# Final RMS norm of the block: row-factor computation, gain scaling and output stage after the last feed-forward products

A Trainium2 kernel in Tile, reviewed for correctness before it was run.

## The reference

~~~python
import math
import jax, jax.numpy as jnp
from jax import lax
import numpy as np
D_MODEL = 1024
BATCH = 1
SEQ = 512
DEPTH = 1
EPS = 1e-6
NEG_BIG = -1e30
LB_FLOOR = 1e-20
A_HEADS = 4
A_HEAD_DIM = 64
A_KV_LATENT = 128
IDX_HEADS = 4
IDX_DIM = 64
MAX_TOPK = 256
Q_BLOCK = 128
N_BUCKETS = 32
MAX_DISTANCE = 128
B_HEADS = 4
B_DK = 64
B_DV = 64
B_GATE_RANK = 16
B_GATE_TAU = 16.0
C_WIDTH = 256
C_BLOCKS = 4
C_CONV = 4
C_EXP = 8.0
D_HEADS = 4
D_DK = 64
D_DV = 64
CHUNK = 64
N_BRANCH = 4
D_FF = 4 * D_MODEL
IN_SPLITS = (
    A_HEADS * A_HEAD_DIM, A_KV_LATENT, IDX_HEADS * IDX_DIM, IDX_DIM, IDX_HEADS,
    B_HEADS * B_DK, B_HEADS * B_DK, B_HEADS * B_DV, B_GATE_RANK, B_HEADS * B_DV,
    C_WIDTH, C_WIDTH,
    D_HEADS * D_DK, D_HEADS * D_DK, D_HEADS * D_DV, D_HEADS * D_DV,
)
IN_COLS = sum(IN_SPLITS)
kernel_name = 'hybrid_dsa_gla_rglru_hgrn2_block'
def rms_norm(x, g):
    xf = x.astype(jnp.float32)
    y = xf * lax.rsqrt(jnp.mean(xf * xf, axis=-1, keepdims=True) + EPS)
    return (y * g.astype(jnp.float32)).astype(x.dtype)
def split_heads(t, n):
    return t.reshape(t.shape[0], t.shape[1], n, -1)
def t5_bucket(dist):
    n = jnp.maximum(dist, 0)
    max_exact = N_BUCKETS // 2
    nf = jnp.maximum(n, max_exact).astype(jnp.float32)
    large = max_exact + (jnp.log(nf / max_exact) / math.log(MAX_DISTANCE / max_exact)
                         * (N_BUCKETS - max_exact)).astype(jnp.int32)
    large = jnp.minimum(large, N_BUCKETS - 1)
    return jnp.where(n < max_exact, n, large)
def dsa_sparse_attention(q, c_kv, iq, ik, iw, w_uk, w_uv, rel_bias):
    Bsz, T = q.shape[0], q.shape[1]
    topk = min(MAX_TOPK, T // 4)
    n_blk = T // Q_BLOCK
    q_lat = jnp.einsum('bthd,hdc->bthc', q, w_uk) * (A_HEAD_DIM ** -0.5)
    iw = iw * (IDX_HEADS ** -0.5 * IDX_DIM ** -0.5)
    key_pos = jnp.arange(T, dtype=jnp.int32)
    b_idx = jnp.arange(Bsz)[:, None, None]
    def to_blocks(a):
        return jnp.swapaxes(a.reshape(Bsz, n_blk, Q_BLOCK, *a.shape[2:]), 0, 1)
    def one_block(blk):
        ql, iqb, iwb, qpos = blk
        rel = jax.nn.relu(jnp.einsum('bqhd,bsd->bqhs', iqb, ik))
        score = jnp.einsum('bqhs,bqh->bqs', rel, iwb).astype(jnp.float32)
        score = jnp.where((key_pos[None, :] <= qpos[:, None])[None], score, NEG_BIG)
        _, idx = lax.top_k(score, topk)
        c_sel = c_kv[b_idx, idx]
        dist = qpos[None, :, None] - idx
        bias = jnp.swapaxes(rel_bias[t5_bucket(dist)], -1, -2).astype(jnp.float32)
        logits = jnp.einsum('bqhc,bqkc->bqhk', ql, c_sel).astype(jnp.float32) + bias
        logits = jnp.where((dist >= 0)[:, :, None, :], logits, NEG_BIG)
        p = jax.nn.softmax(logits, axis=-1).astype(c_sel.dtype)
        return jnp.einsum('bqhk,bqkc->bqhc', p, c_sel)
    o_lat = lax.map(one_block, (to_blocks(q_lat), to_blocks(iq), to_blocks(iw),
                                key_pos.reshape(n_blk, Q_BLOCK)))
    o_lat = jnp.swapaxes(o_lat, 0, 1).reshape(Bsz, T, A_HEADS, A_KV_LATENT)
    return jnp.einsum('bthc,hcd->bthd', o_lat, w_uv)
def chunked_gated_linear_attention(q, k, v, log_g):
    Bsz, T, H, dk = q.shape
    dv = v.shape[-1]
    n = T // CHUNK
    def to_chunks(a):
        return a.reshape(Bsz, n, CHUNK, H, a.shape[-1]).transpose(1, 0, 3, 2, 4)
    xs = (to_chunks(q), to_chunks(k), to_chunks(v), to_chunks(log_g.astype(jnp.float32)))
    causal = jnp.tril(jnp.ones((CHUNK, CHUNK), dtype=bool))[None, None, :, :, None]
    def step(S, inp):
        qi, ki, vi, gi = inp
        b = jnp.cumsum(gi, axis=2)
        b_last = b[:, :, -1, :]
        diff = b[:, :, :, None, :] - b[:, :, None, :, :]
        decay = jnp.where(causal, jnp.exp(jnp.where(causal, diff, 0.0)), 0.0)
        attn = jnp.einsum('bhid,bhjd,bhijd->bhij', qi, ki, decay)
        o = (jnp.einsum('bhij,bhjv->bhiv', attn, vi)
             + jnp.einsum('bhid,bhdv->bhiv', qi * jnp.exp(b), S))
        k_tail = ki * jnp.exp(b_last[:, :, None, :] - b)
        S_new = jnp.exp(b_last)[..., None] * S + jnp.einsum('bhjd,bhjv->bhdv', k_tail, vi)
        return S_new, o
    S0 = jnp.zeros((Bsz, H, dk, dv), jnp.float32)
    _, o = lax.scan(step, S0, xs)
    return o.transpose(1, 0, 3, 2, 4).reshape(Bsz, T, H, dv).astype(v.dtype)
def causal_depthwise_conv(x, w, b):
    T = x.shape[1]
    xp = jnp.pad(x, ((0, 0), (C_CONV - 1, 0), (0, 0)))
    y = xp[:, 0:T] * w[0]
    for j in range(1, C_CONV):
        y = y + xp[:, j:j + T] * w[j]
    return y + b
def block_diag_linear(x, w, b):
    xb = x.reshape(x.shape[0], x.shape[1], C_BLOCKS, -1)
    return jnp.einsum('btni,nij->btnj', xb, w).reshape(x.shape) + b
def rg_lru(x, w_a, b_a, w_x, b_x, lam):
    r = jax.nn.sigmoid(block_diag_linear(x, w_a, b_a)).astype(jnp.float32)
    i = jax.nn.sigmoid(block_diag_linear(x, w_x, b_x)).astype(jnp.float32)
    log_a = -C_EXP * r * jax.nn.softplus(-lam.astype(jnp.float32))
    a = jnp.exp(log_a)
    u = jnp.sqrt(jnp.maximum(-jnp.expm1(2.0 * log_a), 0.0)) * (i * x.astype(jnp.float32))
    def combine(c1, c2):
        a1, u1 = c1
        a2, u2 = c2
        return a1 * a2, a2 * u1 + u2
    _, h = lax.associative_scan(combine, (a, u), axis=1)
    return h.astype(x.dtype)
def setup_inputs(seed: int = 0) -> dict:
    key = jax.random.key(seed)
    ks = iter(jax.random.split(key, 40))
    f32 = jnp.float32
    L, D = DEPTH, D_MODEL
    bs = C_WIDTH // C_BLOCKS
    def nrm(shape, scale):
        return scale * jax.random.normal(next(ks), shape, f32)
    def gain(shape):
        return 1.0 + nrm(shape, 0.02)
    a_pow = jax.random.uniform(next(ks), (L, C_WIDTH), f32, 0.9, 0.999)
    a = a_pow ** (1.0 / C_EXP)
    lru_lambda = jnp.log(a) - jnp.log1p(-a)
    wa = A_HEADS * A_HEAD_DIM
    wb = B_HEADS * B_DV
    wd = D_HEADS * D_DV
    return {
        'x': nrm((BATCH, SEQ, D), 1.0),
        'norm1_g': gain((L, D)),
        'w_in': nrm((L, D, IN_COLS), D ** -0.5),
        'w_gate': nrm((L, D, N_BRANCH * D), D ** -0.5),
        'b_gate': nrm((L, N_BRANCH * D), 0.02),
        'kv_norm_g': gain((L, A_KV_LATENT)),
        'w_uk': nrm((L, A_HEADS, A_HEAD_DIM, A_KV_LATENT), A_HEAD_DIM ** -0.5),
        'w_uv': nrm((L, A_HEADS, A_KV_LATENT, A_HEAD_DIM), A_KV_LATENT ** -0.5),
        'rel_bias': nrm((N_BUCKETS, A_HEADS), 0.2),
        'w_gk2': nrm((L, B_GATE_RANK, B_HEADS * B_DK), B_GATE_RANK ** -0.5),
        'b_gk': nrm((L, B_HEADS * B_DK), 0.1),
        'gla_norm_g': gain((L, B_DV)),
        'conv_w': nrm((L, C_CONV, C_WIDTH), C_CONV ** -0.5),
        'conv_b': nrm((L, C_WIDTH), 0.02),
        'w_rg_a': nrm((L, C_BLOCKS, bs, bs), bs ** -0.5),
        'b_rg_a': nrm((L, C_WIDTH), 0.02),
        'w_rg_x': nrm((L, C_BLOCKS, bs, bs), bs ** -0.5),
        'b_rg_x': nrm((L, C_WIDTH), 0.02),
        'lru_lambda': lru_lambda,
        'lb_param': nrm((L, D_HEADS * D_DK), 0.1),
        'hgrn_norm_g': gain((L, D_DV)),
        'w_br_a': nrm((L, wa, D), wa ** -0.5),
        'w_br_b': nrm((L, wb, D), wb ** -0.5),
        'w_br_c': nrm((L, C_WIDTH, D), C_WIDTH ** -0.5),
        'w_br_d': nrm((L, wd, D), wd ** -0.5),
        'w_out': nrm((L, D, D), D ** -0.5),
        'norm2_g': gain((L, D)),
        'w_ff1': nrm((L, D, D_FF), D ** -0.5),
        'w_ff2': nrm((L, D_FF, D), D_FF ** -0.5),
        'final_norm_g': gain((D,)),
    }
def reference(x, norm1_g, w_in, w_gate, b_gate, kv_norm_g, w_uk, w_uv, rel_bias,
              w_gk2, b_gk, gla_norm_g, conv_w, conv_b, w_rg_a, b_rg_a, w_rg_x, b_rg_x,
              lru_lambda, lb_param, hgrn_norm_g, w_br_a, w_br_b, w_br_c, w_br_d,
              w_out, norm2_g, w_ff1, w_ff2, final_norm_g):
    Bsz, T, D = x.shape
    offsets = np.cumsum(IN_SPLITS)[:-1].tolist()
    lb_soft = jax.nn.softmax(lb_param.astype(jnp.float32), axis=0)
    lower_bounds = jnp.cumsum(lb_soft, axis=0) - lb_soft[0]
    for l in range(DEPTH):
        h = rms_norm(x, norm1_g[l])
        (a_q, a_ckv, a_iq, a_ik, a_iw,
         b_q, b_k, b_v, b_lr, b_r,
         c_x, c_y,
         d_q, d_f, d_i, d_g) = jnp.split(h @ w_in[l], offsets, axis=-1)
        y_a = dsa_sparse_attention(split_heads(a_q, A_HEADS), rms_norm(a_ckv, kv_norm_g[l]),
                                   split_heads(a_iq, IDX_HEADS), a_ik, a_iw,
                                   w_uk[l], w_uv[l], rel_bias).reshape(Bsz, T, -1)
        log_alpha = jax.nn.log_sigmoid((b_lr @ w_gk2[l] + b_gk[l]).astype(jnp.float32)) / B_GATE_TAU
        o_b = chunked_gated_linear_attention(split_heads(b_q, B_HEADS) * (B_DK ** -0.5),
                                             split_heads(b_k, B_HEADS), split_heads(b_v, B_HEADS),
                                             split_heads(log_alpha, B_HEADS))
        y_b = (rms_norm(o_b, gla_norm_g[l]) * jax.nn.silu(split_heads(b_r, B_HEADS))).reshape(Bsz, T, -1)
        xc = causal_depthwise_conv(c_x, conv_w[l], conv_b[l])
        y_c = rg_lru(xc, w_rg_a[l], b_rg_a[l], w_rg_x[l], b_rg_x[l], lru_lambda[l]) * jax.nn.gelu(c_y)
        lb = lower_bounds[l]
        log_f = jnp.logaddexp(jnp.log(jnp.maximum(lb, LB_FLOOR)),
                              jnp.log1p(-lb) + jax.nn.log_sigmoid(d_f.astype(jnp.float32)))
        o_d = chunked_gated_linear_attention(split_heads(jax.nn.silu(d_q), D_HEADS),
                                             split_heads(-jnp.expm1(log_f), D_HEADS),
                                             split_heads(d_i, D_HEADS), split_heads(log_f, D_HEADS))
        y_d = (rms_norm(o_d, hgrn_norm_g[l]) * jax.nn.silu(split_heads(d_g, D_HEADS))).reshape(Bsz, T, -1)
        gates = jax.nn.sigmoid(h @ w_gate[l] + b_gate[l]).reshape(Bsz, T, N_BRANCH, D)
        merged = (gates[:, :, 0] * (y_a @ w_br_a[l]) + gates[:, :, 1] * (y_b @ w_br_b[l])
                  + gates[:, :, 2] * (y_c @ w_br_c[l]) + gates[:, :, 3] * (y_d @ w_br_d[l]))
        x = x + merged @ w_out[l]
        h2 = rms_norm(x, norm2_g[l])
        x = x + jnp.square(jax.nn.relu(h2 @ w_ff1[l])) @ w_ff2[l]
    return rms_norm(x, final_norm_g)
_first_inputs = setup_inputs
def setup_inputs(seed=0):
    import zlib
    import numpy as np
    out = dict(_first_inputs(seed))
    spreads = {}
    factors = {'b_gate': 8.0,
     'kv_norm_g': 37.193,
     'rel_bias': 2.739,
     'b_gk': 4.112,
     'gla_norm_g': 199.654,
     'b_rg_a': 200.0,
     'b_rg_x': 200.0,
     'hgrn_norm_g': 187.227,
     'norm2_g': 14.878,
     'final_norm_g': 25.453,
     'conv_b': 64.0,
     'w_rg_a': 24.472,
     'lru_lambda': 30.272,
     'conv_w': 8.0,
     'w_rg_x': 8.0,
     'w_br_c': 8.0}
    for name, (base, spread) in spreads.items():
        noise = np.random.default_rng([zlib.crc32(name.encode()), seed]).standard_normal(out[name].shape)
        drawn = base * np.exp(spread * noise) if base else spread * noise
        out[name] = __import__('jax').numpy.asarray(drawn.astype(out[name].dtype))
    for name, factor in factors.items():
        out[name] = (out[name] * factor).astype(out[name].dtype)
    return out
_drawn_inputs = setup_inputs
def setup_inputs(seed=0):
    import zlib
    import numpy as np
    out = dict(_drawn_inputs(seed))
    spreads = {}
    factors = {'rel_bias': 16.766,
     'gla_norm_g': 16.307,
     'hgrn_norm_g': 16.313,
     'final_norm_g': 8.677,
     'kv_norm_g': 8.0,
     'norm2_g': 3.936}
    for name, (base, spread) in spreads.items():
        noise = np.random.default_rng([zlib.crc32(name.encode()), seed]).standard_normal(out[name].shape)
        drawn = base * np.exp(spread * noise) if base else spread * noise
        out[name] = __import__('jax').numpy.asarray(drawn.astype(out[name].dtype))
    for name, factor in factors.items():
        out[name] = (out[name] * factor).astype(out[name].dtype)
    return out
~~~

## The kernel before

This version passed the check below.

Parts that the change does not touch are left out, as marked.

~~~python
import math
from contextlib import ExitStack, contextmanager
import numpy as np
import concourse.bass as bass
import concourse.tile as tile
from concourse import mybir
F32 = mybir.dt.float32
FR = mybir.dt.float32r
U8 = mybir.dt.uint8
AF = mybir.ActivationFunctionType
OP = mybir.AluOpType
AX = mybir.AxisListType
T = 512
D = 1024
KT = D // 128
DFF = 4 * D
NH = 4
EPS = 1e-6
NEG = -1e30
SENT = -3e38
TOPK = min(256, T // 4)
LB_FLOOR = 1e-20
LN_SHIFT = 40
LEVELS = (32, 16, 8, 4, 2, 1)
TCARGS = {"schedule_with_timeline_sim": True}
NPM_BANKS, NA_BANKS, NG_BANKS = 3, 3, 2
AHEAD = 6
LAG = 3
PIECES = 2
LO0, LO1 = 5, 24
P0 = 4
WARM, WARMN = 10, 128
NZ, NY, NG = 13, 8, 2
PLACE = {"rg0": 212, "kup0": 421, "lg00": 440, "pT00": 521, "lg01": 569, "lg20": 827, "bkt0": 1126}
BANDS = {"dma": 0, "ev": 100000, "split": 200000, "norm": 250000, "C": 300000, "A": 400000, "D": 500000, "B": 600000, "left": 800000,
         "mm": 900000}
IN_SPLITS = (256, 128, 256, 64, 4, 256, 256, 256, 16, 256, 256, 256, 256, 256, 256, 256)
IN_NAMES = ("a_q", "a_ckv", "a_iq", "a_ik", "a_iw", "b_q", "b_k", "b_v", "b_lr", "b_r",
            "c_x", "c_y", "d_q", "d_f", "d_i", "d_g")
IN_OFF = dict(zip(IN_NAMES, np.concatenate([[0], np.cumsum(IN_SPLITS)[:-1]]).tolist()))
FF1 = [j * 16 + 2 * g + kk for g in range(8) for kk in range(2) for j in range(2)]
PRODS = (
# ... lines 43 to 50 left out
GATES = (2, 0, 3, 1)
# ... lines 52 to 69 left out
UNITS = unit_list()
UNIT_OF = {u: n for n, u in enumerate(UNITS)}
UNIT_AT = np.concatenate([[0], np.cumsum([128 * unit_width(u) for u in UNITS])]).tolist()
PV = {}
# ... lines 74 to 78 left out
NPV = _n
PM = {"wuk": 0, "wuv": 256, "rga": 512, "rgx": 768, "gk2": 1024}
NPM = 1280
NB = 383
NCN = 384
# ... lines 84 to 109 left out
def body(tc, xT, wts, pv_in, pm_in, relb, cn_in, cn2_in, mk_in, gf_in, outT, dbg=None):
    nc = tc.nc
    V, S, P, G, SY = nc.vector, nc.scalar, nc.tensor, nc.gpsimd, nc.sync
# ... lines 113 to 121 left out
    cst = es.enter_context(tc.tile_pool(name="cst", bufs=1))
    raws = es.enter_context(tc.tile_pool(name="raws", bufs=2))
    whl = es.enter_context(tc.tile_pool(name="whl", bufs=2 * PIECES))
    psm = es.enter_context(tc.tile_pool(name="psm", bufs=NPM_BANKS, space=bass.MemoryType.PSUM))
    psb = es.enter_context(tc.tile_pool(name="psb", bufs=1, space=bass.MemoryType.PSUM))
    dr = es.enter_context(tc.tile_pool(name="dr", bufs=1, space=bass.MemoryType.DRAM))
    def bank(name):
        return psb.tile([128, T], F32, tag="g", bufs=NG_BANKS, name=name)
    def abank(name):
        return psb.tile([128, T], F32, tag="a", bufs=NA_BANKS, name=name)
    def mbank(name):
        return psm.tile([128, T], F32, tag="m", name=name)
# ... lines 134 to 140 left out
    def next_unit(kind, nblk, parts=1, cuts=1):
# ... lines 142 to 146 left out
        raw = raws.tile([128, 1280], F32, tag="raw", name=f"raw{n}")
# ... lines 148 to 152 left out
    def split(n, raw, w, nblk, cuts=1):
# ... lines 154 to 156 left out
        for i in range(PIECES):
            hi = whl.tile([128, 1280 // PIECES], FR, tag="hi", name=f"hi{n}_{i}")
            lo = whl.tile([128, 1280 // PIECES], FR, tag="lo", name=f"lo{n}_{i}")
# ... lines 160 to 191 left out
    B = Branch
    persist = es.enter_context(tc.tile_pool(name="hn", bufs=1))
    zp = es.enter_context(tc.tile_pool(name="zp", bufs=1))
    early = ExitStack()
    ep = early.enter_context(tc.tile_pool(name="ep", bufs=1))
    def mk_alloc(pool, tag, bufs):
        def alloc(name, dt=F32):
            return pool.tile([128, T], dt, tag=tag, bufs=bufs, name=name)
# ... lines 200 to 202 left out
    with band("dma"):
        pv = cst.tile([128, NPV], F32, name="pv")
        SY.dma_start(pv, pv_in)
    def load_constants():
        cn = cst.tile([128, NCN], F32, name="cn")
        SY.dma_start(cn, cn_in)
        pm = cst.tile([128, NPM], F32, name="pm")
        SY.dma_start(pm, pm_in)
        rb = cst.tile([33, 4], F32, name="rb")
        SY.dma_start(rb, relb)
        b31 = cst.tile([128, 4], F32, name="b31")
        SY.dma_start(b31, bass.AP(tensor=relb.tensor, offset=relb.offset + 31 * 4, ap=[[0, 128], [1, 4]]))
        mk = cst.tile([128, len(LEVELS) * 128], U8, name="mk")
        nmk = len(LEVELS) * 64
        for j in range(2):
            mf = ep.tile([128, T], F32, name=f"mf{j}")
# ... lines 219 to 224 left out
    with band("split"):
        ones = cst.tile([128, 128], F32, name="ones")
        G.memset(ones, 1.0)
        seg = cst.tile([128, T], F32, tag="seg", bufs=1, name="seg")
# ... lines 229 to 232 left out
    with band("split"):
        ones_r = cst.tile([128, 128], FR, name="ones_r")
        V.tensor_copy(ones_r, ones)
        eps = cst.tile([128, 1], F32, name="eps")
        G.memset(eps, EPS)
        lead = cst.tile([128, 32], F32, name="lead")
        G.memset(lead, 0.0)
        G.memset(lead[:, 0:1], 1.0)
        sel = cst.tile([128, 2, 128], FR, name="sel")
# ... lines 242 to 248 left out
        for n in "bd":
            lone[n] = cst.tile([128, 2, 2, 4], F32, name=f"lone{n}")
            G.memset(lone[n], 0.0)
    def behind(later, earlier):
        for i in later:
            for e in earlier:
                tc.add_manual_dep(i.ins, e.ins.name, mybir.DependencyInfo(mybir.DependencyClass.NoSync,
# ... lines 256 to 267 left out
    rs_acts = []
    def rsqrt_newton(name, ps, scale, alloc, before=(), after=()):
        v, t, y = (alloc(name + n)[:, 0:ps.shape[-1]] for n in "vly")
        i1 = S.activation(t, ps, AF.Ln, scale=scale, bias=eps)
# ... lines 272 to 281 left out
    def load_x(k):
        x = ep.tile([128, T], F32, name=f"x{k}")
        hl2 = persist.tile([128, 2, T], FR, tag=f"p{k}", name=f"xh{k}")
# ... lines 285 to 293 left out
    Z = {}
# ... lines 295 to 320 left out
    bones = cst.tile([128, 128], FR, name="bones")
# ... lines 322 to 324 left out
    with band("norm"):
# ... lines 326 to 338 left out
        n1 = lambda name: zp.tile([128, T], F32, tag="rstd", bufs=1, name=name) if name == "n1y" else et(name)
        rstd = rsqrt_newton("n1", ps, 1.0 / D, n1)
        rst = cst.tile([128, 4], F32, name="rst")
# ... lines 342 to 366 left out
    ap_ = es.enter_context(tc.tile_pool(name="ap", bufs=1, reuse_waits="tile"))
    gp = es.enter_context(tc.tile_pool(name="gp", bufs=1, reuse_waits="tile"))
    yp = es.enter_context(tc.tile_pool(name="yp", bufs=1, reuse_waits="tile"))
    A_TAGS = {"sc": 2, "sn": 2, "L": 4, "pT": 4, "rel": 4, "kup0": 1, "kup1": 1, "vup0": 1, "vup1": 1}
    G_TAGS = {"b": 1, "eb": 1, "qe": 1, "dl": 1, "ktm": 1, "at0": 1, "at1": 1, "k": 1, "g": 1, "q": 1, "w": 5}
# ... lines 372 to 375 left out
    def yt(name, dt=F32):
        return yp.tile([128, T], dt, tag="y", bufs=NY, name=name)
    def gt_(tag, name, dt=F32):
        tag = {"wl": "w", "dd": "w", "nw": "w", "th": "w"}.get(tag, tag)
        return gp.tile([128, T], dt, tag=tag, bufs=G_TAGS[tag], name=name)
    B_ROLES = {"b": "kup0", "eb": "kup1", "qe": "vup0", "dl": "vup1", "ktm": "sc", "at0": "sc", "at1": "sn", "g": "sn",
               "wl": "rel", "dd": "L", "nw": "L", "th": "pT"}
    def bt_(role, name, dt=F32):
        return at_(B_ROLES[role])(name, dt)
    def in_tile(n, j, scale=1.0):
        ps = std_tile(("in", n, j), f"{n}{j}", xh, xl)
        with band("ev"):
# ... lines 388 to 391 left out
    SH = {}
    ix = {}
    with band("norm"):
        for n in ("iq0", "iq1", "ik"):
            h, l = zt(f"{n}h", FR), yp.tile([128, T], FR, tag="mg", bufs=KT, name=f"{n}l")
# ... lines 397 to 399 left out
    def branch_a():
        with band("A"):
# ... lines 402 to 407 left out
            rvd = dr.tile([4, NB], F32, name="rvd")
            SY.dma_start(rvd, rv)
            rvw = dr.tile([128, 4 * NB], F32, name="rvw")
            a = rvd[:, :]
            SY.dma_start(rvw, bass.AP(tensor=a.tensor, offset=a.offset, ap=[[0, 128], [1, 4 * NB]]))
            toep = cst.tile([128, NH, 256], F32, tag="toep", bufs=1, name="toep")
# ... lines 414 to 417 left out
            iwt = cst.tile([128, 16], F32, name="iwt")
# ... lines 419 to 448 left out
            def select(qt, sc):
                nk = (qt + 1) * 128
                for rnd in range(TOPK // 8):
                    m8 = cst.tile([128, 8], F32, tag="m8", bufs=2, name=f"m8_{qt}_{rnd}")
# ... lines 453 to 484 left out
            def attend(qt):
                nk = (qt + 1) * 128
                for j in range(2):
# ... lines 488 to 495 left out
                    for i, lg in enumerate(lgs):
                        h = 2 * j + i
                        L = at_("L")(f"L{qt}{h}")
                        nm = cst.tile([128, 1], F32, tag="nm", bufs=4, name=f"nm{qt}{h}")
# ... lines 500 to 509 left out
                        sm = cst.tile([128, 1], F32, tag="sm", bufs=4, name=f"sm{qt}{h}")
# ... lines 511 to 553 left out
    def branch_c():
        with band("C"):
            c = lambda n: cst.tile([128, 2], F32, name="c_" + n)
# ... lines 557 to 574 left out
            TAGS = [dict(xc="b", ta="eb", tx="qe", a="at0", a2="at1", th="dl", hs="ktm", y2="w"),
                    dict(xc="k", ta="g", tx="q", a="w", a2="w", th="w", hs="w", y2="w")]
            ct = lambda n, j: gt_(TAGS[j][n], f"{n}{j}")
            XC, TA, TX, E = [], [], [], []
# ... lines 579 to 645 left out
    def gla(pre, gt_, bank, F, q, k, g, sc, vtok, gn, r, out_h, out_l):
# ... lines 647 to 649 left out
        eb = gt_("eb", f"{pre}eb{F}")
        S.activation(eb, b, AF.Exp, scale=sc)
        qe = gt_("qe", f"{pre}qe{F}")
        V.tensor_mul(qe, q, eb)
        dl = gt_("dl", f"{pre}dl{F}")
        b3 = n3(b)
        V.tensor_sub(n3(dl)[:, 0:3], b3[:, 0:3, 127:128].to_broadcast([128, 3, 128]), b3[:, 0:3])
        S.activation(dl[:, 0:384], dl[:, 0:384], AF.Exp, scale=sc)
        V.tensor_mul(dl[:, 0:384], dl[:, 0:384], k[:, 0:384])
        pt = bank(f"{pre}kt{F}")
# ... lines 660 to 668 left out
        st = cst.tile([128, 192], F32, tag=f"{pre}st{F if pre == 'b' else 0}", bufs=1, name=f"{pre}S{F}")
        V.tensor_copy(st[:, 0:64], ps[:, 0:64])
        for c in range(1, 3):
            V.scalar_tensor_tensor(st[:, c * 64:(c + 1) * 64], st[:, (c - 1) * 64:c * 64], eb[:, c * 128 + 127:c * 128 + 128],
                                   ps[:, c * 64:(c + 1) * 64], op0=OP.mult, op1=OP.add)
        pr = lone[pre]
        q3, k3 = n3(q), n3(k)
        for p in range(2):
            o = p * 64
            V.tensor_mul(pr[o:o + 64, :, p], q3[o:o + 64, :, 0::64].rearrange("p c t -> p t c"),
                         k3[o:o + 64, :, 0::64].rearrange("p c t -> p t c"))
        at = [gt_(f"at{p}", f"{pre}at{F}{p}") for p in range(2)]
        for t in range(2):
            rows = slice(64 * t, 32 + 64 * t)
            B.matmul(f"{pre}ln{F}", pt[rows, 384 + t * 8:392 + t * 8], lead, pr[:, t], start=True, stop=True)
        for p in range(2):
            G.memset(at[p], 0.0)
            for t in range(2):
                rows = slice(64 * t, 32 + 64 * t)
                V.tensor_copy(n3(at[p])[rows, :, 64 * t], pt[rows, 384 + t * 8 + p * 4:388 + t * 8 + p * 4])
        for s in (64,) + LEVELS:
            h4 = lambda t: t.rearrange("p (n two s) -> p n two s", two=2, s=s)
# ... lines 691 to 693 left out
            b4, d4, w4, q4, k4, g4 = h4(b), h4(dd), h4(wl), h4(q), h4(k), h4(g)
            n = LEVELS.index(s) if s < 64 else None
            if s == 1:
                i_exp = S.activation(d4[:, :, 1], g4[:, :, 1], AF.Exp, scale=sc)
                V.tensor_mul(w4[:, :, 0], q4[:, :, 1], k4[:, :, 1])
                G.tensor_mul(d4[:, :, 1], q4[:, :, 1], d4[:, :, 1])
# ... lines 700 to 713 left out
                for p in range(2):
                    V.copy_predicated(odd(at[p]), odd(mk[:, n * 128:(n + 1) * 128]).to_broadcast([128, 4, 64]),
                                      pair[p][:, 0:256].rearrange("p (c n) -> p c n", c=4))
                continue
            bm = b4[:, :, 1, 0:1].to_broadcast([128, nb, s])
            G.tensor_sub(d4[:, :, 0], bm, b4[:, :, 0])
            G.tensor_sub(d4[:, :, 1], b4[:, :, 1], bm)
            S.activation(dd, dd, AF.Exp, scale=sc)
            if s == 64:
                V.tensor_mul(w4[:, :, 1], q4[:, :, 1], d4[:, :, 1])
                V.tensor_mul(d4[:, :, 0], k4[:, :, 0], d4[:, :, 0])
            else:
                V.tensor_mul(wl, q, dd)
                kd = lambda t: t.rearrange("p (n t) -> p n t", t=2 * s)[:, :, 0:s + 1]
# ... lines 728 to 730 left out
            for c in range(4):
                for p in (1, 0):
                    o = p * 64
                    if s == 64:
                        mms.append(B.matmul(f"{pre}al{F}{s}", pair[p][0:64, c * 64:(c + 1) * 64], dd[o:o + 64, c * 128:c * 128 + 64],
                                            wl[o:o + 64, c * 128 + 64:c * 128 + 128], start=True, stop=True))
                    else:
                        cc = slice(c * 128, (c + 1) * 128)
                        mms.append(B.matmul(f"{pre}al{F}{s}", pair[p][:, cc], dd[o:o + 64, cc], wl[o:o + 64, cc], start=True, stop=True))
            in_line(mms)
            for p in range(2):
                if s == 64:
                    S.copy(n3(at[p])[0:64, :, 64:128], pair[p][0:64, 0:256].rearrange("p (c i) -> p c i", i=64))
                else:
                    blk = lambda t: t.rearrange("p (c n t) -> p c n t", n=64 // s, t=2 * s)[:, :, :, s:]
                    V.copy_predicated(blk(at[p]), blk(mk[:, n * 128:(n + 1) * 128]).to_broadcast([128, 4, 64 // s, s]),
                                      blk(pair[p]))
        po = bank(f"{pre}o{F}")
        clear = []
        for c in range(4):
            cc = slice(c * 128, (c + 1) * 128)
            for p in range(2):
                o = p * 64
                i = B.matmul(f"{pre}o{F}", po[o:o + 64, cc], vtok[c][:, (2 * F + p) * 64:(2 * F + p + 1) * 64], at[p][:, cc],
                             start=c == 0, stop=False, skip_group_check=True)
                if c == 0:
                    clear.append(i)
                else:
                    behind([i], clear[p:p + 1])
        for c in range(1, 4):
            cc = slice(c * 128, (c + 1) * 128)
            for p in range(2):
                o = p * 64
                i = B.matmul(f"{pre}o{F}", po[o:o + 64, cc], st[o:o + 64, (c - 1) * 64:c * 64], qe[o:o + 64, cc], start=False, stop=c == 3,
                             skip_group_check=True)
                behind([i], clear[p:p + 1])
        ob, sq = gt_("dl", f"{pre}ob{F}"), gt_("wl", f"{pre}sq{F}")
        S.copy(ob, po)
        S.activation(sq, ob, AF.Square)
        ps = bank(f"{pre}ms{F}")
        sums(ps, bones, sq, lambda nm, dt: gt_("nw", f"{pre}{nm}{F}", dt), G, f"{pre}ms{F}")
        i_ln = S.preload_act_table_set("natural_log_exp_and_others")
        behind([i_ln], [i_exp])
# ... lines 774 to 776 left out
        def finish(more=()):
            th = gt_("th", f"{pre}th{F}")
            behind([S.activation(th, r, AF.Tanh)], acts + list(more))
            V.scalar_tensor_tensor(th, th, 1.0, r, op0=OP.add, op1=OP.mult)
            G.tensor_mul(ob, ob, th)
            dump(f"y{pre}{F}", ob)
# ... lines 783 to 786 left out
    def branch_d():
        with band("D"):
            c = lambda n: cst.tile([128, 2], F32, name="d_" + n)
# ... lines 790 to 793 left out
            V.tensor_sub(ex, lbp, mx)
            S.activation(ex, ex, AF.Exp)
            V.reciprocal(sm, ex)
            V.tensor_mul(sm, sm, ex)
            V.tensor_sub(lb, sm, sm)
            V.tensor_scalar(lbm, lb, LB_FLOOR, None, op0=OP.max)
            V.tensor_scalar(one, lb, -1.0, 1.0, op0=OP.mult, op1=OP.add)
            S.activation(c1, lbm, AF.Ln, scale=2.0 ** LN_SHIFT)
            V.tensor_scalar(c1, c1, -LN_SHIFT * math.log(2.0), None, op0=OP.add)
            S.activation(c2, one, AF.Ln)
            V.tensor_sub(c21, c2, c1)
            V.tensor_sub(dk, lb, lbm)
            yh, yl = [], []
            for F in range(2):
# ... lines 808 to 810 left out
                if F == 0:
                    acts.append(S.preload_act_table_set("natural_log_exp_and_others"))
                    behind(acts, SH["sqrt"])
                S.activation(t, z, AF.Abs)
                acts.append(S.activation(t, t, AF.Exp, scale=-1.0))
                acts.append(S.activation(l1, t, AF.Ln, bias=1.0))
                y0 = gt_("g", f"dy0{F}")
                V.scalar_tensor_tensor(y0, z, 0.0, l1, op0=OP.min, op1=OP.subtract)
                d1 = gt_("w", f"dd1{F}")
                S.activation(d1, y0, AF.Abs, bias=c21[:, F:F + 1])
                acts.append(S.activation(d1, d1, AF.Exp, scale=-1.0))
                acts.append(S.activation(d1, d1, AF.Ln, bias=1.0))
                V.tensor_scalar(y0, y0, c2[:, F:F + 1], c1[:, F:F + 1], op0=OP.add, op1=OP.max)
                G.tensor_add(y0, y0, d1)
                dump(f"logf{F}", y0)
                acts.append(S.activation(l1, l1, AF.Exp, scale=-1.0))
                V.scalar_tensor_tensor(t, z, 0.0, t, op0=OP.is_le, op1=OP.max)
                G.tensor_mul(t, t, l1)
                G.tensor_scalar(t, t, one[:, F:F + 1], dk[:, F:F + 1], op0=OP.mult, op1=OP.add)
                dump(f"dk{F}", t)
                zq = Z[f"d_q{F}"]
                th = gt_("q", f"dth{F}")
                i_silu = S.activation(th, zq, AF.Tanh)
                if F == 0:
                    behind(acts[1:], acts[:1])
                    behind([i_silu], acts[1:])
                else:
                    behind(acts, [i_ln])
                    behind([i_silu], acts)
                    fin(acts)
                V.scalar_tensor_tensor(th, th, 1.0, zq, op0=OP.add, op1=OP.mult)
                fin, i_ln = gla("d", gt_, bank, F, th, t, y0, 1.0, vtok(1), pvc("hgrng"), Z[f"d_g{F}"], yh, yl)
            fin()
            SH[3] = (yh, yl)
    def branch_b():
        with band("B"):
            yh, yl = [], []
            for F in range(2):
# ... lines 849 to 851 left out
                z, t = alloc("g", f"bz{F}"), alloc("th", f"bt{F}")
                V.tensor_scalar(z, ps, pvc("bgk", F), None, op0=OP.add)
                S.activation(t, z, AF.Abs)
                acts = [S.activation(t, t, AF.Exp, scale=-1.0), S.activation(t, t, AF.Ln, bias=1.0)]
                V.scalar_tensor_tensor(z, z, 0.0, t, op0=OP.min, op1=OP.subtract)
                dump(f"logal{F}", z)
# ... lines 858 to 861 left out
    hbg = cst.tile([128, 32], F32, name="hbg")
    V.tensor_scalar_mul(hbg, pv[:, PV["bgate"]:PV["bgate"] + 32], 0.5)
    right = {how: dr.tile([512, 2048], F32, name=f"right{n}") for n, (_, _, how, _) in enumerate(PRODS) if len(how) > 2}
    def whole(ij):
        n = UNIT_OF["ff2", int(ij[0]) - 1, int(ij[1]) - 1, 0]
        return wts[UNIT_AT[n]:UNIT_AT[n] + 512 * 2048].rearrange("(p w) -> p w", p=512)
    pieces = [(how, slice(c * 128, (c + 1) * 128)) for _, _, how, _ in PRODS if "+" in how for c in range(4)]
    def begin_sum(n, after):
        how, rows = pieces[n]
        with band("ev"):
            behind([S.dma_start(right[how][rows], whole(how[:2])[rows])], after)
    def add_sum(n, after):
        how, rows = pieces[n]
        with band("ev"):
            behind([G.dma_start(right[how][rows], whole(how[3:])[rows], accum_op=OP.add, max_dma_last_dim=4096)], after)
    merged = [yp.tile([128, T], F32, tag="mg", bufs=KT, name=f"mg{m}") for m in range(KT)]
    i_gate = []
    def gates(n, is_first, last):
        mh, ml = [], []
        for m in range(KT):
            ps, hi, lo = std_tile(("gate", n, m), f"gt{n}{m}", xh, xl)
            with band("ev"):
                gt = yp.tile([128, T], F32, tag="gt", bufs=NG, name=f"gt{n}{m}")
                step = GATES.index(n) * KT + m
                if 2 <= step < 2 + len(pieces):
                    begin_sum(step - 2, i_gate or [stream["copy"]])
                V.tensor_mul(gt, ps, rstd)
                i_gate[:] = [S.activation(gt, gt, AF.Tanh, scale=0.5, bias=hbg[:, n * 8 + m:n * 8 + m + 1])]
            yh, yl = SH[n]
            with band("mm"):
# ... lines 892 to 894 left out
            with band("ev"):
                if is_first:
                    V.scalar_tensor_tensor(merged[m], gt, 1.0, ps, op0=OP.add, op1=OP.mult)
                else:
                    V.scalar_tensor_tensor(gt, gt, 1.0, ps, op0=OP.add, op1=OP.mult)
                    i_add = G.tensor_add(merged[m], merged[m], gt)
                    if step >= 16 and step % 2 == 0:
                        add_sum((step - 16) // 2, [i_add])
                if last is not None:
                    dump(f"mg{m}", merged[m])
                    h, l = last(f"mgh{m}", FR), last(f"mgl{m}", FR)
                    S.activation(h, merged[m], AF.Copy, scale=0.5)
                    V.scalar_tensor_tensor(l, merged[m], 0.5, h.bitcast(F32), op0=OP.mult, op1=OP.subtract)
                    mh.append(h)
# ... lines 909 to 914 left out
    for n in ("d_f", "d_q"):
        for j in range(2):
            in_tile(n, j, 1.0 if n == "d_f" else 0.5)
    vt = {}
    for n in range(2):
        for j in range(2):
            hi, lo = next_unit(("in_v", n, j), 4)
            with band("mm"):
                if j == 0:
                    pss = [mbank(f"m_v{n}{c}") for c in range(2)]
                for kk in range(4):
                    k = 4 * j + kk
                    for c in range(4):
                        cc = slice(c * 128, (c + 1) * 128)
                        mms = mm3(pss[c // 2][:, c % 2 * 256:(c % 2 + 1) * 256], xh[k][:, cc], xl[k][:, cc], hi[kk], lo[kk],
                                  k == 0 and c % 2 == 0, k == KT - 1 and c % 2 == 1)
                        if k == 0 and c % 2 == 0:
                            i_clear = mms[0]
                        elif k == 0:
                            behind(mms, [i_clear])
        with band("ev"):
            for c in range(2):
                v = zt(f"vt{n}{c}")
                for i in range(2):
                    S.activation(v[:, i * 256:(i + 1) * 256], pss[c][:, i * 256:(i + 1) * 256], AF.Copy,
                                 scale=rst[:, 2 * c + i:2 * c + i + 1])
                vt[n, c] = v
                dump(f"vt{n}{c}", v)
# ... lines 943 to 946 left out
    branch_d()
    gates(2, True, None)
    for n, s in (("b_q", 0.125), ("b_k", 1.0), ("b_r", 0.5)):
        for j in range(2):
            in_tile(n, j, s)
    branch_b()
    gates(0, False, None)
    gates(3, False, None)
    a_slots = slots(ap_, A_TAGS)
    def place(lst):
        it = iter(lst)
        def alloc(name, dt=F32):
            pool, tag, n = next(it)
            return pool.tile([128, T], dt, tag=tag, bufs=n, name=name)
# ... lines 961 to 964 left out
    yy = lambda name, dt=F32: yp.tile([128, T], dt, tag="y", bufs=NY, name=name)
    x2, fh, fl = [], [], []
    acc = x2a("acc2")
    for m in range(KT):
        hi, lo = next_unit(("out", m), KT)
        with band("dma"):
            xr = yp.tile([128, T], F32, tag="gt", bufs=NG, name=f"xr{m}")
# ... lines 972 to 976 left out
        with band("ev"):
# ... lines 978 to 981 left out
            f2 = persist.tile([128, 2, T], FR, tag=f"p{m}", name=f"fh{m}")
            h, l = f2[:, 0], f2[:, 1]
            S.activation(h, x2[m], AF.Copy, scale=pvc("g2", m))
            V.scalar_tensor_tensor(l, x2[m], pvc("g2", m), h.bitcast(F32), op0=OP.mult, op1=OP.subtract)
            fh.append(h)
            fl.append(l)
            if m == 0:
                S.activation(acc, x2[m], AF.Square)
            else:
                sq = yy(f"s2{m}")
                S.activation(sq, x2[m], AF.Square)
                i_acc = G.tensor_add(acc, acc, sq)
                if m % 2:
                    add_sum(8 + m // 2, [i_acc])
    xt, r2 = {}, {}
    def turn():
        for t in range(4):
            for j in range(2):
                with band("mm"):
                    ps = bank(f"xt{t}{j}")
                    for c in range(4):
                        P.transpose(ps[:, c * 128:(c + 1) * 128], x2[4 * j + c][:, t * 128:(t + 1) * 128], ident)
                with band("ev"):
                    xt[t, j] = yp.tile([128, T], F32, tag="mg", bufs=KT, name=f"xt{t}{j}")
                    S.copy(xt[t, j], ps)
        with band("mm"):
            ps = bank("ms2")
            for t in range(4):
                P.matmul(ps[:, t:t + 1], acc[:, t * 128:(t + 1) * 128], ones[:, 0:1], start=True, stop=True)
        with band("ev"):
            r = cst.tile([128, 8], F32, name="r2")
            V.tensor_scalar(r[:, 4:8], ps[:, 0:4], 1.0 / D, EPS, op0=OP.mult, op1=OP.add)
            V.reciprocal(r[:, 0:4], r[:, 4:8])
            V.tensor_scalar_mul(r[:, 4:8], r[:, 0:4], -1.0)
            for t in range(4):
                r2[t, 1], r2[t, -1] = r[:, t:t + 1], r[:, 4 + t:5 + t]
    hid = place(slots(zp, {"z": NZ, "rstd": 1}) + a_slots + [g_slots[9], g_slots[0]])
    singles = g_slots[1:9] + g_slots[10:] + [(yp, "gt", NG)] * 2 + [(cst, "seg", 1)]
    turns = {"left": 0, "raw": 0}
    H, left = {}, {}
    def prepare_left(n, g, after=()):
        plus, minus = PRODS[n][0:2]
        t = H[plus, g]
        if minus is not None:
            with band("left"):
                t = yy(f"q{n}{g}")
                behind([V.tensor_sub(t, H[plus, g], H[minus, g])], after[1:])
        left[n, g] = t
    def split_left(n, g, after=()):
        t = left[n, g]
        with band("left"):
            k = turns["left"] % 12
            turns["left"] += 1
            if k < 8:
                h, l = (pool.tile([128, T], FR, tag=tag, bufs=bufs, name=f"l{n}{g}{'hl'[i]}")
                        for i, (pool, tag, bufs) in enumerate(singles[2 * k:2 * k + 2]))
            else:
                h = persist.tile([128, 2, T], FR, tag=f"p{k - 8}", name=f"l{n}{g}")
                h, l = h[:, 0], h[:, 1]
            behind([S.copy(h, t)], after[:1])
            behind([V.tensor_sub(l, t, h.bitcast(F32))], after[1:])
            left[n, g] = h, l
    def difference(c):
        with band("left"):
            a, b = yy(f"da{c}"), yy(f"db{c}")
            rows = slice(c * 32, (c + 1) * 32)
            v = lambda ap: ap[rows].rearrange("a (b w) -> (a b) w", w=512)
            how = "11-22"
# ... lines 1050 to 1053 left out
        return i_sub
    i_ln = None
    for n, f in enumerate(FF1):
        j, g, kk = f // 16, f % 16 // 2, f % 2
        ps = std_tile(("ff1", f), f"f{f}", fh, fl)
        with band("ev"):
            if kk == 0:
                for i in range(2):
                    H[(i, j), g] = hid(f"hd{i}{j}{g}")
            t = yy(f"t{f}")
            S.activation(t, ps, AF.Relu)
            for i in range(2):
                c = slice(i * 256, (i + 1) * 256)
                V.scalar_tensor_tensor(H[(i, j), g][:, kk * 256:(kk + 1) * 256], ps[:, c], 0.0, t[:, c],
                                       op0=OP.max, op1=OP.mult)
            if n == 2:
                turn()
        if j == 1 and kk == 1:
            prepare_left(0, g)
            split_left(0, g)
        if n % 2 and n // 2 < 16:
            i_sub = difference(n // 2)
            if n // 2 < 4:
                add_sum(12 + n // 2, [i_sub])
    with band("ev"):
        i_ln = S.preload_act_table_set("natural_log_exp_and_others")
        behind([i_ln], i_gate)
    def right_unit(n, g):
        how = PRODS[n][2]
        if len(how) > 2:
            src = right[how][g * 64:(g + 1) * 64].rearrange("a (b w) -> (a b) w", w=1024)
        else:
            src = whole(how)[g * 64:(g + 1) * 64].rearrange("a (b w) -> (a b) w", w=1024)
        k = turns["raw"] % 6
        turns["raw"] += n > 0
        if n == 0 and g % 3 == 2:
            raw = cst.tile([128, D], F32, tag="toep", bufs=1, name=f"w{n}{g}")
        elif n == 0 or k % 3 == 0:
            raw = raws.tile([128, 1280], F32, tag="raw", name=f"w{n}{g}")[:, 0:1024]
        else:
            raw = persist.tile([128, 2, T], F32, tag=f"p{(4, 5, 6, 7)[k // 3 * 2 + k % 3 - 1]}", name=f"w{n}{g}")
            raw = raw.rearrange("p a b -> p (a b)")
        with band("dma"):
            SY.dma_start(raw, src)
        return split(len(UNITS) + n * 8 + g, raw, 1024, 2)
    ssq = cst.tile([128, 8], F32, name="ssq")
    def row_out(t):
        v = cst.tile([128, 4], F32, tag="fv", bufs=2, name=f"fv{t}")
        s, l, y, u = (v[:, i:i + 1] for i in range(4))
        V.tensor_add(s, ssq[:, 2 * t:2 * t + 1], ssq[:, 2 * t + 1:2 * t + 2])
        S.activation(l, s, AF.Ln, scale=1.0 / D, bias=eps)
        V.tensor_scalar(s, s, 1.0 / D, EPS, op0=OP.mult, op1=OP.add)
        S.activation(y, l, AF.Exp, scale=-0.5)
        V.tensor_mul(u, s, y)
        V.scalar_tensor_tensor(u, u, -0.5, y, op0=OP.mult, op1=OP.mult)
        V.scalar_tensor_tensor(y, u, 1.5, y, op0=OP.add, op1=OP.mult)
        for j in range(2):
            o = yy(f"out{t}{j}")
            if j in pre.get(t, ()):
                S.activation(o, pre[t][j], AF.Copy, scale=y)
            else:
                V.scalar_tensor_tensor(o, xt[t, j], y, gf[:, j * 512:(j + 1) * 512], op0=OP.mult, op1=OP.mult)
            SY.dma_start(outT[t, :, j * 512:(j + 1) * 512], o)
    todo = {}
    for _, _, _, outs in PRODS:
        for i, j, _ in outs:
            todo[i, j] = todo.get((i, j), 0) + 1
    pre = {}
    for n, (_, _, _, outs) in enumerate(PRODS):
        if n == 1:
            with band("dma"):
                gf = cst.tile([128, D], F32, tag="toep", bufs=1, name="gf")
                SY.dma_start(gf, bass.AP(tensor=gf_in.tensor, offset=gf_in.offset, ap=[[0, 128], [1, D]]))
        with band("mm"):
            pss = [(mbank if n % 2 else abank)(f"m_g{n}{t}") for t in range(2)]
        blocks, mms = {}, []
        order = [(k, t) for k in range(16) for t in range(2)]
        if n == len(PRODS) - 1:
            order = order[:-2 * LAG] + sorted(order[-2 * LAG:], key=lambda o: o[::-1])
        for k, t in order:
            if k not in blocks:
                hi, lo = right_unit(n, k // 2)
                lh, ll = left[n, k // 2]
                for kk in range(2):
                    c = slice(kk * 256, (kk + 1) * 256)
                    blocks[k + kk] = lh[:, c], ll[:, c], hi[kk], lo[kk]
                after = [stream["copy"], stream["lo"]]
                q = n * 8 + k // 2
                if q + 8 < len(PRODS) * 8:
                    prepare_left(*divmod(q + 8, 8), after)
                if 8 <= q + AHEAD < len(PRODS) * 8:
                    split_left(*divmod(q + AHEAD, 8), after)
            with band("mm"):
                lh_, ll_, hi_, lo_ = blocks[k]
                c = slice(t * 128, (t + 1) * 128)
                mms += mm3(pss[t], lh_[:, c], ll_[:, c], hi_, lo_, k == 0, k == 15)
        if n == len(PRODS) - 1:
            in_line(mms[-6 * LAG:])
        for i, j, sign in outs:
            todo[i, j] -= 1
        for t in range(2):
            for i, j, sign in outs:
                tt = 2 * i + t
                with band("ev"):
                    if todo[i, j]:
                        o = yy(f"o{n}{tt}{j}")
                        S.activation(o, pss[t], AF.Copy, scale=r2[tt, sign])
                        G.dma_start(xt[tt, j], o, accum_op=OP.add)
                        continue
                    V.scalar_tensor_tensor(xt[tt, j], pss[t], r2[tt, sign], xt[tt, j], op0=OP.mult, op1=OP.add)
                    S.activation(yy(f"sq{tt}{j}"), xt[tt, j], AF.Square, accum_out=ssq[:, 2 * tt + j:2 * tt + j + 1])
                    if (i, j) == (0, 1):
                        pre[tt] = {1: yy(f"pre{tt}")}
                        G.tensor_mul(pre[tt][1], xt[tt, j], gf[:, 512:1024])
                    if todo[i, 0] == 0 and todo[i, 1] == 0:
                        row_out(tt)
    for g, n in PLACE.items():
        behind(groups[g], [main[n]])
    es.close()
def pack(inp):
    f = {k: np.asarray(v) for k, v in inp.items()}
    w_in, w_gate, w_out = f["w_in"][0], f["w_gate"][0], f["w_out"][0]
    ff1, ff2 = f["w_ff1"][0], f["w_ff2"][0]
    br = [f[f"w_br_{c}"][0] for c in "abcd"]
    dt = w_in.dtype
    def cols(n, a=0, b=None):
        o = IN_OFF[n]
        return w_in[:, o + a:o + (b if b is not None else IN_SPLITS[IN_NAMES.index(n)])]
    wide = np.zeros((D, 512), dt)
    wide[:, 0:128] = cols("a_ckv")
    wide[:, 128:384] = cols("a_iq")
    wide[:, 384:448] = cols("a_ik")
    wide[:, 448:452] = cols("a_iw")
    wide[:, 480:496] = cols("b_lr")
    vw = np.concatenate([cols("b_v"), cols("d_i")], 1)
    w = np.empty(UNIT_AT[-1], dt)
    def kt(a):
        return a.reshape(-1, 128, a.shape[1]).transpose(1, 0, 2).reshape(128, -1)
    for n, u in enumerate(UNITS):
        if u[0] == "in_first":
            a = wide[u[1] * 256:(u[1] + 1) * 256]
        elif u[0] == "in":
            a = cols(u[1], u[2] * 128, (u[2] + 1) * 128)
        elif u[0] == "in_v":
            a = vw[u[2] * 512:(u[2] + 1) * 512, u[1] * 256:(u[1] + 1) * 256]
        elif u[0] == "gate":
            c = u[1] * D + u[2] * 128
            a = np.concatenate([w_gate[:, c:c + 128], br[u[1]][:, u[2] * 128:(u[2] + 1) * 128]])
        elif u[0] == "out":
            a = w_out[:, u[1] * 128:(u[1] + 1) * 128]
        elif u[0] == "ff1":
            a = ff1[:, u[1] * 128:(u[1] + 1) * 128]
        else:
            r = u[1] * 2048 + u[3] * 256
            a = ff2[r:r + 256, u[2] * 512:(u[2] + 1) * 512]
        w[UNIT_AT[n]:UNIT_AT[n + 1]] = kt(a).reshape(-1)
    pv = np.empty((128, NPV), dt)
    def put(name, a):
        pv[:, PV[name]:PV[name] + a.shape[1]] = a
# ... lines 1213 to 1238 left out
    return {"xT": np.ascontiguousarray(f["x"][0].T).reshape(KT, 128, T), "wts": w, "pv": pv, "pm": pm,
            "relb": relb, "cn": cn, "cn2": cn2, "mk": mk, "gf": f["final_norm_g"].reshape(1, D)}
def kernel(**inputs):
    import concourse.bacc as _bacc
# ... lines 1243 to 1245 left out
    for name, a in pack(inputs).items():
        a = np.ascontiguousarray(a)
        arrays[f"in_{name}_dram"] = a
        args.append(nc.dram_tensor(f"in_{name}_dram", a.shape, mybir.dt.from_np(a.dtype), kind="ExternalInput").ap())
    args.append(nc.dram_tensor("out_0_dram", (4, 128, D), F32, kind="ExternalOutput").ap())
# ... lines 1251 to 1256 left out
~~~

## The change

The change shortens the tail after the last product. The factor sqrt(D) goes into the gain tile `gf` ahead of time, and D*EPS is added early to the sum of squares of the column half j=1. That lets the row factor be a plain `rsqrt` of a sum, through Ln, Exp and one Newton step. For row 0 both halves are multiplied by the gain beforehand and finished on GpSimd. The last half to finish, (1,0), is evacuated and squared in two pieces so that VectorE and ScalarE overlap.

~~~diff
--- before.py
+++ after.py
@@ -1095,22 +1095,30 @@
             raw = raw.rearrange("p a b -> p (a b)")
         with band("dma"):
             SY.dma_start(raw, src)
         return split(len(UNITS) + n * 8 + g, raw, 1024, 2)
-    ssq = cst.tile([128, 8], F32, name="ssq")
-    def row_out(t):
+    ssq = cst.tile([128, 12], F32, name="ssq")
+    def factor(t):
         v = cst.tile([128, 4], F32, tag="fv", bufs=2, name=f"fv{t}")
-        s, l, y, u = (v[:, i:i + 1] for i in range(4))
-        V.tensor_add(s, ssq[:, 2 * t:2 * t + 1], ssq[:, 2 * t + 1:2 * t + 2])
-        S.activation(l, s, AF.Ln, scale=1.0 / D, bias=eps)
-        V.tensor_scalar(s, s, 1.0 / D, EPS, op0=OP.mult, op1=OP.add)
-        S.activation(y, l, AF.Exp, scale=-0.5)
+        s, y, u = (v[:, i:i + 1] for i in range(3))
+        q = ssq[:, 3 * t:3 * t + 3]
+        if t == 1:
+            i1 = V.tensor_scalar(s, q[:, 1:2], q[:, 2:3], q[:, 0:1], op0=OP.add, op1=OP.add)
+        else:
+            i1 = V.tensor_add(s, q[:, 1:2], q[:, 0:1])
+        S.activation(u, s, AF.Ln)
+        S.activation(y, u, AF.Exp, scale=-0.5)
         V.tensor_mul(u, s, y)
         V.scalar_tensor_tensor(u, u, -0.5, y, op0=OP.mult, op1=OP.mult)
         V.scalar_tensor_tensor(y, u, 1.5, y, op0=OP.add, op1=OP.mult)
+        return y
+    def row_out(t):
+        y = factor(t)
         for j in range(2):
             o = yy(f"out{t}{j}")
-            if j in pre.get(t, ()):
+            if t == 0:
+                G.tensor_scalar(o, pre[t][j], y, None, op0=OP.mult)
+            elif j in pre.get(t, ()):
                 S.activation(o, pre[t][j], AF.Copy, scale=y)
             else:
                 V.scalar_tensor_tensor(o, xt[t, j], y, gf[:, j * 512:(j + 1) * 512], op0=OP.mult, op1=OP.mult)
             SY.dma_start(outT[t, :, j * 512:(j + 1) * 512], o)
@@ -1123,8 +1131,10 @@
         if n == 1:
             with band("dma"):
                 gf = cst.tile([128, D], F32, tag="toep", bufs=1, name="gf")
                 SY.dma_start(gf, bass.AP(tensor=gf_in.tensor, offset=gf_in.offset, ap=[[0, 128], [1, D]]))
+            with band("left"):
+                V.tensor_scalar_mul(gf, gf, math.sqrt(D))
         with band("mm"):
             pss = [(mbank if n % 2 else abank)(f"m_g{n}{t}") for t in range(2)]
         blocks, mms = {}, []
         order = [(k, t) for k in range(16) for t in range(2)]
@@ -1159,13 +1169,21 @@
                         o = yy(f"o{n}{tt}{j}")
                         S.activation(o, pss[t], AF.Copy, scale=r2[tt, sign])
                         G.dma_start(xt[tt, j], o, accum_op=OP.add)
                         continue
-                    V.scalar_tensor_tensor(xt[tt, j], pss[t], r2[tt, sign], xt[tt, j], op0=OP.mult, op1=OP.add)
-                    S.activation(yy(f"sq{tt}{j}"), xt[tt, j], AF.Square, accum_out=ssq[:, 2 * tt + j:2 * tt + j + 1])
-                    if (i, j) == (0, 1):
-                        pre[tt] = {1: yy(f"pre{tt}")}
-                        G.tensor_mul(pre[tt][1], xt[tt, j], gf[:, 512:1024])
+                    sq = yy(f"sq{tt}{j}")
+                    n_half = 2 if (tt, j) == (1, 0) else 1
+                    for k in range(n_half):
+                        c = slice(k * 512 // n_half, (k + 1) * 512 // n_half)
+                        V.scalar_tensor_tensor(xt[tt, j][:, c], pss[t][:, c], r2[tt, sign], xt[tt, j][:, c],
+                                               op0=OP.mult, op1=OP.add)
+                        at = 3 * tt + (0 if j else 1 + k)
+                        S.activation(sq[:, c], xt[tt, j][:, c], AF.Square, accum_out=ssq[:, at:at + 1])
+                    if j == 1:
+                        V.tensor_scalar_add(ssq[:, 3 * tt:3 * tt + 1], ssq[:, 3 * tt:3 * tt + 1], D * EPS)
+                    if j == 1 and i == 0 or (tt, j) == (0, 0):
+                        pre.setdefault(tt, {})[j] = yy(f"pre{tt}{j}")
+                        G.tensor_mul(pre[tt][j], xt[tt, j], gf[:, j * 512:(j + 1) * 512])
                     if todo[i, 0] == 0 and todo[i, 1] == 0:
                         row_out(tt)
     for g, n in PLACE.items():
         behind(groups[g], [main[n]])
~~~

## The check

The check is the build for the chip, then a run in the instruction-level simulator with its race detector on. The run must end, and the outputs must be finite and agree with the reference within bounds. The ways it can end:

A. it passes
B. a data race: two accesses to the same memory (SBUF, PSUM or DRAM) that nothing orders, a PSUM bank conflict among them
C. a semaphore race: a wait that different increments can meet, or an increment or clear that is not ordered with a wait and can change what the wait sees
D. deadlock or hang: instructions wait on each other for ever, whether the build finds the cycle, the simulator stops, or the run times out
E. NaN or inf turns up in an output or on the way
F. wrong values: finite, but they differ from the reference by more than the check allows
G. a read of memory that was never written or still holds another tile's data, or an access out of bounds
H. the build refuses the kernel: no space, an operand or instruction that the hardware rules do not allow, or a check of the builder such as low-precision accumulation
I. the chip stops the program with an error

## The review, before the run

**Algebra of the factor.** The reference needs x·g·rsqrt(ss/D + EPS), which equals x·(g·sqrt(D))·rsqrt(ss + D·EPS). `V.tensor_scalar_mul(gf, gf, math.sqrt(D))` multiplies by exactly 32. All three output paths use the scaled `gf`: the `pre` products, and the direct `scalar_tensor_tensor` for rows 1 (j=0), 2 and 3. No path keeps the old 1/D scale. The Newton lines are unchanged and refer to `s`, which is now ss + D·EPS.

**Columns of `ssq`.** `at = 3 * tt + (0 if j else 1 + k)` gives j=1 column 3t and j=0 column 3t+1. Row 1 with j=0 also uses column 5, because `n_half` is 2 only there. `factor(1)` adds columns 4, 5 and 3; the other rows add 3t+1 and 3t. Columns 2, 8 and 11 are never written and never read, so no NaN enters. The highest slice is 9:12 of 12. D·EPS is added once per row, under `if j == 1`, after that column's `accum_out`. This holds whichever half finishes first.

**Ordering on `ssq` and `fv`.** ScalarE writes a column, VectorE adds EPS in place, then VectorE sums. All are tile accesses that Tile tracks, so semaphores are generated. `u` takes Ln, feeds Exp, and is overwritten only after that, first by the later `tensor_mul`. `fv` has two slots, and each tile is released by the last reader of `y`.

**`gf` in the `toep` slot.** The slot's earlier users are `toep`, then `w02` and `w05` of product 0. The DMA waits for the release of `w05`. The new multiply follows the DMA and precedes every `gf` reader in code order. VectorE may stall on this DMA, but it depends only on product 0's splits, so there is no cycle.

**`pre` lookup.** `row_out(0)` needs `pre[0][0]` and `pre[0][1]`. Each is set when its half becomes final, before the `row_out` test in the same iteration, so there is no KeyError. Row 1 has only j=1, and rows 2 and 3 have none; `pre.get(t, ())` covers both.

**Slots of tag `y` (NY = 8).** The only new tile is `pre00`. `PRODS` is not shown, but the code suggests that (0,0) finishes last. `pre01` and `pre11` are then held, and the tail adds `sq00, pre00, out00, out01, sq10, out10, out11`. At most three `pre` tiles are held, which leaves five slots for tiles that retire by themselves. `sq10` must take its slot after `out01`, which waits for row 0's factor. That factor never needs row 1, so this costs time only.

**PSUM.** The split evacuation reads `pss[t][:, c]` on VectorE alone after the accumulation ends. ScalarE squares `xt` from SBUF, and GpSimd touches only `pre`, `xt`, `gf`, `y` and `o` in SBUF. The PSUM page of the Trainium skill bars GpSimd from PSUM, and no such operand appears.

**Operands.** `G.tensor_scalar` with a per-partition pointer already appears in branch D. The two pointer scalars of `V.tensor_scalar` are both fp32, so they have the same dtype, as the VectorE scalar-operand rule in the Trainium skill requires. `V.tensor_scalar_add` is not used in the visible code, but it is a sibling of `tensor_scalar_mul`.

**Numerics.** With norm2 gain near 58.6, relu² has an rms near 4.2e3, so final x is around 4e3 and ss around 2e10, or 2^34. Ln gives about 24. An error of 1e-5 in Exp is squared away by the Newton step. `pre` is around 3e7, far from overflow. D·EPS is negligible beside ss.

**Python scope.** `k`, `c`, `at` and `sq` are rebound only after the matmul loop has used its own values. The next product reassigns `k`. No matmuls are added, so the `PLACE` indices into `main` stay valid.

The least trusted place is the `y`-slot order in the tail together with the new VectorE wait on `gf`. Both close as scheduling delay, not a cycle.

A 92%, B 1%, C 0.5%, D 2%, E 0.5%, F 2%, G 0.5%, H 1%, I 0.5%

Forecast: A

## The result

The version passed the check. It also gave the right result on a Trainium2 chip.

## An earlier try

An earlier version of this change produced NaN or inf:

~~~text
NonfiniteError: fv2_7832 has 128 nonfinite elements, 100%
~~~

From that version to this one:

~~~diff
--- before.py
+++ after.py
@@ -1046,18 +1046,19 @@
             a, b = yy(f"da{c}"), yy(f"db{c}")
             rows = slice(c * 32, (c + 1) * 32)
             v = lambda ap: ap[rows].rearrange("a (b w) -> (a b) w", w=512)
             how = "11-22"
             SY.dma_start(a, v(whole(how[:2])))
             SY.dma_start(b, v(whole(how[3:])))
             i_sub = G.tensor_sub(a, a, b)
             G.dma_start(v(right[how]), a)
         return i_sub
+    i_ln = None
     for n, f in enumerate(FF1):
         j, g, kk = f // 16, f % 16 // 2, f % 2
         ps = std_tile(("ff1", f), f"f{f}", fh, fl)
         with band("ev"):
             if kk == 0:
                 for i in range(2):
                     H[(i, j), g] = hid(f"hd{i}{j}{g}")
             t = yy(f"t{f}")
             S.activation(t, ps, AF.Relu)
@@ -1068,18 +1069,21 @@
             if n == 2:
                 turn()
         if j == 1 and kk == 1:
             prepare_left(0, g)
             split_left(0, g)
         if n % 2 and n // 2 < 16:
             i_sub = difference(n // 2)
             if n // 2 < 4:
                 add_sum(12 + n // 2, [i_sub])
+    with band("ev"):
+        i_ln = S.preload_act_table_set("natural_log_exp_and_others")
+        behind([i_ln], i_gate)
     def right_unit(n, g):
         how = PRODS[n][2]
         if len(how) > 2:
             src = right[how][g * 64:(g + 1) * 64].rearrange("a (b w) -> (a b) w", w=1024)
         else:
             src = whole(how)[g * 64:(g + 1) * 64].rearrange("a (b w) -> (a b) w", w=1024)
         k = turns["raw"] % 6
         turns["raw"] += n > 0
         if n == 0 and g % 3 == 2:
@@ -1095,19 +1099,20 @@
     ssq = cst.tile([128, 12], F32, name="ssq")
     def factor(t):
         v = cst.tile([128, 4], F32, tag="fv", bufs=2, name=f"fv{t}")
         s, y, u = (v[:, i:i + 1] for i in range(3))
         q = ssq[:, 3 * t:3 * t + 3]
         if t == 1:
             i1 = V.tensor_scalar(s, q[:, 1:2], q[:, 2:3], q[:, 0:1], op0=OP.add, op1=OP.add)
         else:
             i1 = V.tensor_add(s, q[:, 1:2], q[:, 0:1])
-        V.tensor_scalar(y, s, 0.0, -0.5, op0=OP.add, op1=OP.mult)
+        S.activation(u, s, AF.Ln)
+        S.activation(y, u, AF.Exp, scale=-0.5)
         V.tensor_mul(u, s, y)
         V.scalar_tensor_tensor(u, u, -0.5, y, op0=OP.mult, op1=OP.mult)
         V.scalar_tensor_tensor(y, u, 1.5, y, op0=OP.add, op1=OP.mult)
         return y
     def row_out(t):
         y = factor(t)
         for j in range(2):
             o = yy(f"out{t}{j}")
             if t == 0:
~~~

## Why

**The seed of the Newton step decides it.** `factor` computes s, takes a seed y, and applies one step, y·(1.5 − 0.5·s·y²). The step is accurate for a seed near 1/sqrt(s). This version gets the seed from `S.activation(u, s, AF.Ln)` and `S.activation(y, u, AF.Exp, scale=-0.5)`, which is exp(−0.5·ln s).

The earlier try had `V.tensor_scalar(y, s, 0.0, -0.5, op0=OP.add, op1=OP.mult)`, so y = −s/2. Then `V.tensor_mul(u, s, y)` gives −s²/2. The next line gives −s³/8, and the last gives about s⁴/16. That exceeds fp32 (2^128) once s is above about 2^33.

The tool found 128 nonfinite elements in `fv2_7832`, a tile of row 2. The code that builds s is the same in both versions, and this version ended finite. So s was finite and the overflow came from the step, which puts s above about 2^33 in that row. This fits the review's estimate of 2e10. The diff between the two also adds a table preload, but the failing `factor` had no activation, so the preload cannot explain the overflow.

**Accuracy of the good seed.** The Trainium skill's ScalarE page reports Exp errors of under 200 ULP on the ranges it gives, [1, 2) and [-10, 10], a relative error near 2e-5. The argument here is near −12, outside those ranges, and Ln adds an error for which the page gives no figure. One Newton step leaves about 1.5 times the square of a seed error of that size, below fp32 resolution.

**Scaling.** Dropping 1/D from the sum needs sqrt(D) in the gain. `V.tensor_scalar_mul(gf, gf, math.sqrt(D))` stands right after the load at `n == 1`, ahead of every read of `gf` in code order, and Tile orders the later readers behind it. All three output paths use the scaled tile. Without that line the output would be 32 times too small. Scaling only the `pre` products would have broken rows 1, 2 and 3, which also read `gf` directly.

**Columns of `ssq`.** `at = 3 * tt + (0 if j else 1 + k)` puts half j=1 in column 3t and half j=0 in 3t+1. The second piece of (1, 0) goes to column 5. `factor(1)` alone reads three columns. Columns 2, 8 and 11 stay unwritten, so using the three-term sum for every row would have read memory that was never written.

**In-place steps.** The two pieces of (1, 0) cover columns 0:256 and 256:512 without overlap. Each piece updates `xt` and then squares it into its own column. The add of `D * EPS` follows the `accum_out` that fills column 3t, so the sum is not overwritten afterwards.

**`pre` and its slots.** `pre[0][0]` and `pre[0][1]` are set before `row_out(tt)` in the iteration that finishes each half, so the lookups `pre[t][j]` of row 0 succeed; the other rows go through `pre.get(t, ())`. The one extra `y` tile is `pre00`. The build and run ended, so the eight slots suffice.

**Not settled.** With s above 2^33, one unit in the last place is at least 1024, while D·EPS is about 0.001. Adding it cannot be seen in the sum for such a row, so on such rows the pass says nothing about where EPS belongs. The tool message shows that size for row 2; for the other rows it is an estimate. The order in which halves finish depends on `PRODS`, which is left out. Whether the change saves time is not shown.

## On a chip

Little is left open: the result states that this version also gave the right result on a Trainium2 chip. The Trainium skill's ScalarE page gives measured Exp errors but none for Ln. The chip result rests on the stated run and covers no other inputs.

## The review in hindsight

The forecast A was right. The deciding step was the algebra together with the seed: "which equals x·(g·sqrt(D))·rsqrt(ss + D·EPS)", then "An error of 1e-5 in Exp is squared away by the Newton step". The earlier try shows this was the right place to look, because the same Newton lines with a bad seed overflowed. The estimate of ss near 2^34 agrees with that failure, which needs s above about 2^33.

The column map of `ssq`, including the unwritten columns 2, 8 and 11, was worked out from the lines and held. The slot argument leaned on a guess about the order in `PRODS`, and the review said so.

One step stopped short. "D·EPS is negligible beside ss" was filed as a point of safety. It also means that a missing EPS add, or a wrong constant of that small size, would leave no trace in the sums of such rows, so that add stood on the algebra alone.

## What to carry to other kernels

When a reciprocal square root is refined by a Newton step, check the seed at the real size of the sum: a seed y far above 1/sqrt(s) in magnitude gives about 0.5·s·y³ in magnitude, which can leave fp32 in one step, and a seed far below it gives a finite but wrong factor. When a scale moves from a sum into a gain, follow every path that reads the gain. Compare added constants with the resolution of the sum as well, because a term below it is not tested by a passing run.
